# A change to a kernel

A Trainium2 kernel in raw Bass. Each change is traced through the code before it is run; then its result is given, and at the end why.

## The inputs

From the reference program:

~~~python
D_MODEL = 1024
BATCH = 1
SEQ = 1024
DEPTH = 1
HEAD_DIM = 64
BLOCK_Q = 128
NORM_EPS = 1e-6
NEG_INF = -1e30
ATTN_SCALE = HEAD_DIM ** -0.5
SWA_HEADS = 4
SWA_KV_HEADS = 2
SWA_GROUP = SWA_HEADS // SWA_KV_HEADS
SWA_WINDOW = 128
FOX_HEADS = 4
SB_HEADS = 4
DSA_HEADS = 4
IDX_HEADS = 4
IDX_DIM = 64
IDX_SCALE = IDX_DIM ** -0.5
DSA_TOPK_MAX = 256
T5_BUCKETS = 32
T5_MAX_DISTANCE = 128
T5_HEADS = SWA_HEADS + DSA_HEADS
N_BRANCHES = 4
BRANCH_WIDTH = 4 * HEAD_DIM
N_GROUPS = 4
EXPERTS_PER_GROUP = 8
N_EXPERTS = N_GROUPS * EXPERTS_PER_GROUP
EXPERT_FF = 512
TOP_K_IN_GROUP = 2
MOE_BLOCK = 128
IN_COLS = sum(IN_SPLITS)
kernel_name = 'hybrid_gated_swa_fox_stickbreak_dsa_hmoe'
_drawn_inputs = setup_inputs
def setup_inputs(seed: int = 0) -> dict:
    key = jax.random.key(seed)
    ks = jax.random.split(key, 17)
    f32 = jnp.float32
    nrm = lambda k, shp: jax.random.normal(k, shp, f32)
    return {
        'x': nrm(ks[0], (BATCH, SEQ, D_MODEL)),
        'norm_mix_g': 1.0 + 0.02 * nrm(ks[1], (DEPTH, D_MODEL)),
        'w_in': nrm(ks[2], (DEPTH, D_MODEL, IN_COLS)) * D_MODEL ** -0.5,
        'forget_bias': jax.random.uniform(ks[3], (DEPTH, FOX_HEADS), f32, 1.0, 5.0),
        'attn_sinks': 0.5 * nrm(ks[4], (DEPTH, SWA_HEADS)),
        'qk_gain': 1.0 + 0.02 * nrm(ks[5], (DEPTH, 3, 2, HEAD_DIM)),
        'w_branch': nrm(ks[6], (DEPTH, N_BRANCHES, BRANCH_WIDTH, D_MODEL)) * BRANCH_WIDTH ** -0.5,
        'w_out': nrm(ks[7], (DEPTH, D_MODEL, D_MODEL)) * D_MODEL ** -0.5,
        't5_table': 0.5 * nrm(ks[8], (T5_BUCKETS, T5_HEADS)),
        'norm_ffn_g': 1.0 + 0.02 * nrm(ks[9], (DEPTH, D_MODEL)),
        'w_router_group': nrm(ks[10], (DEPTH, D_MODEL, N_GROUPS)) * D_MODEL ** -0.5,
        'b_router_group': 0.01 * nrm(ks[11], (DEPTH, N_GROUPS)),
        'w_router_expert': nrm(ks[12], (DEPTH, D_MODEL, N_EXPERTS)) * D_MODEL ** -0.5,
        'b_router_expert': 0.01 * nrm(ks[13], (DEPTH, N_EXPERTS)),
        'w_expert_up': nrm(ks[14], (DEPTH, N_EXPERTS, D_MODEL, 2 * EXPERT_FF)) * D_MODEL ** -0.5,
        'w_expert_down': nrm(ks[15], (DEPTH, N_EXPERTS, EXPERT_FF, D_MODEL)) * EXPERT_FF ** -0.5,
    }
def setup_inputs(seed=0):
    import zlib
    import numpy as np
    out = dict(_drawn_inputs(seed))
    spreads = {}
    factors = {'attn_sinks': 200.0, 'qk_gain': 4.021, 'b_router_group': 10.437, 'b_router_expert': 3.004}
    for name, (base, spread) in spreads.items():
        noise = np.random.default_rng([zlib.crc32(name.encode()), seed]).standard_normal(out[name].shape)
        drawn = base * np.exp(spread * noise) if base else spread * noise
        out[name] = jnp.asarray(drawn.astype(out[name].dtype))
    for name, factor in factors.items():
        out[name] = (out[name] * factor).astype(out[name].dtype)
    return out
~~~

## The kernel

This version passes the check below. Parts that the changes do not touch are left out, as marked.

~~~python
from contextlib import ExitStack, contextmanager
import numpy as np
import concourse.bass as bass
from concourse import mybir
ALU = mybir.AluOpType
ACT = mybir.ActivationFunctionType
AX = mybir.AxisListType.X
F32 = mybir.dt.float32
FR = mybir.dt.float32r
BF16 = mybir.dt.bfloat16
I32 = mybir.dt.int32
U32 = mybir.dt.uint32
# ... lines 13 to 15 left out
KC = D // P
NT = T // P
HALF = 512
HD = 64
NH = 4
# ... lines 21 to 32 left out
BAND = 2 * P
# ... lines 34 to 47 left out
    def sem(name):
        made.append(nc.alloc_semaphore(name))
        return made[-1]
# ... lines 51 to 90 left out
        sem = top.enter_context(semaphores(nc))
        ring = WeightRing(nc, sem, next_address(nc))
        landed = [[sem(f"{name}_stored{s}") for s in range(2)] for name in ("x2", "h2")]
        g_stored = [sem(f"gates_stored{s}") for s in range(2)]
        with ExitStack() as mem:
            selm = mem.enter_context(nc.sbuf_tensor("selm", [P, sum(range(3, NT + 1)), P], F32))
            sel_at = {i: sum(range(3, i + 1)) for i in range(2, NT)}
            late = mem.enter_context(ExitStack())
            with ExitStack() as early:
                hT = [early.enter_context(nc.sbuf_tensor(f"hT{n}", [P, KC, T], FR)) for n in ("_hi", "_lo")]
                stream = GateStream(nc, early, early.enter_context(semaphores(nc)))
                project(nc, a, ident, hT, stream, selm, sel_at, qkh, qkl, vtok)
                slots_qk = HeadSlots(nc, late, late.enter_context(semaphores(nc)))
                select_and_gate(nc, a, hT, stream, slots_qk, selm, sel_at, qkh, qkl, gatesT, crow, t5line, g_stored)
            oh_at = next_address(nc)
            oh, ol = [mem.enter_context(nc.sbuf_tensor(f"o{n}", [P, KC, T], FR)) for n in ("_hi", "_lo")]
            mix(nc, a, ident, lg, slots_qk, selm, sel_at, oh_at, oh, ol, qkh, qkl, vtok, crow, gatesT, out, h2d, landed, ring, g_stored)
        ring.add_parts(nc, top)
        eblk = top.enter_context(nc.sbuf_tensor("eblk", [1, MAX_BLOCKS + 2], I32))
        pairs = top.enter_context(nc.sbuf_tensor("pairs", [1, 1], I32))
        route_and_experts(nc, a, ident, lg, eblk, pairs, slots, h2d, out, ring, landed)
class GateStream:
    def __init__(self, nc, c, sem):
        sb = lambda n, s, d=F32: c.enter_context(nc.sbuf_tensor(n, s, d))
        self.raw = [sb(f"gs_raw{s}", [P, KC * P]) for s in range(3)]
        self.wh = [sb(f"gs_wh{s}", [P, KC, P], FR) for s in range(2)]
        self.wl = [sb(f"gs_wl{s}", [P, KC, P], FR) for s in range(2)]
        self.fg = sb("gs_fg", [NH, T])
        self.out_parts = [sb(f"gs_out{part}", [P, T], FR) for part in ("_hi", "_lo")]
        self.banks = [c.enter_context(nc.psum_tensor(f"gs_banks{s}", [P, KC, P], F32)) for s in range(2)]
        self.w_loaded = [sem(f"gs_w_loaded{s}") for s in range(3)]
        self.stored = sem("gs_stored")
# ... lines 123 to 129 stand in the diff
FIRST_UNIT_CHUNK = 5
EARLY_ROUNDS = (QK_CHUNKS - FIRST_UNIT_CHUNK - 2) + (QK_CHUNKS - FIRST_UNIT_CHUNK - 6)
def project(nc, a, ident, hT, stream, selm, sel_at, qkh, qkl, vtok):
    outs = [t.rearrange("(c p) t -> c p t", p=P) for t in (qkh, qkl)]
    x = a["x"]
    V0, V1 = V_SIDE[0], V_SIDE[1] + EXTRA
    with_one = lambda t, w: t[:, 0:w // HD * (HD + 1)].rearrange("p (h d) -> p h d", d=HD + 1)
    with ExitStack() as c:
        sb = lambda n, s, d=F32: c.enter_context(nc.sbuf_tensor(n, s, d))
        sem = c.enter_context(semaphores(nc))
        raw, wh, wl = stream.raw, stream.wh, stream.wl
        w_loaded, w_high, w_low = stream.w_loaded, stream.w_high, stream.w_low
        xt = [sb(f"pj_x{s}", [P, D]) for s in range(3)]
        g = sb("pj_g", [P, D])
        ss = sb("pj_ss", [P, NT])
        ls = sb("pj_ls", [P, NT])
        rs = sb("pj_rs", [P, NT])
        align(nc, c, "pj_gap0")
        vh_at = next_address(nc)
        vh = sb("pj_vh", [P, KC, V0], FR)
        vl = sb("pj_vl", [P, KC, V0], FR)
        gc = sb("pj_gain", [P, QK_CHUNKS])
        heads_mean = sb("pj_heads_mean", [P, P])
        over_vh = lambda name, n, cols, d=F32: nc.alloc_sbuf_tensor_at(name, [P, cols], d, offset=vh_at + n * HALF * 4)
        sq = [over_vh(f"pj_sq{h}", h, HALF) for h in range(2)]
        sq_lo = [over_vh(f"pj_sq_lo{h}", h, HALF, FR) for h in range(2)]
        sq_hi = [over_vh(f"pj_sq_hi{h}", 2 + h, HALF, FR) for h in range(2)]
        mean_parts = over_vh("pj_mean_parts", 4, P, FR)
        rc = [sb(f"pj_rc{h}", [P, HALF]) for h in range(2)]
        ob = sb("pj_out", [P, T])
        oh, ol = stream.out_parts
        stored = stream.stored
        align(nc, c, "pj_gap1")
        iqk = sb("pj_iqk", [P, NH + 2, T], FR)
        iq, ik = iqk[:, 0:NH, :], iqk[:, NH:, :]
        small = sb("pj_small", [P, NT, EXTRA])
        iw = sb("pj_iw", [P, NT, NH])
        later = sb("pj_later", [P, P])
        top8 = [sb(f"pj_top8{s}", [P, 8]) for s in range(2)]
        r = xt[0:2]
        vh1, vl1 = (iqk[:, 3 * part:3 * part + 3, :].rearrange("p a t -> p (a t)").rearrange("p (k n) -> p k n", k=KC)[:, :, 0:V1]
                    for part in range(2))
        ps = [[c.enter_context(nc.psum_tensor(f"pj_ps{s}{h}", [P, HALF], F32)) for h in range(2)] for s in range(2)]
# ... lines 173 to 178 stand in the diff
        gain_done = sem("pj_gain_done")
        consts = sem("pj_consts")
        x_act = sem("pj_x_act")
        x_scaled = sem("pj_x_scaled")
        x_turned = sem("pj_x_turned")
        h_high = sem("pj_h_high")
        h_low = sem("pj_h_low")
        multiplied = [sem(f"pj_multiplied{h}") for h in range(2)]
        evacuated = [sem(f"pj_evacuated{h}") for h in range(2)]
        squared = sem("pj_squared")
        sq_high = sem("pj_sq_high")
        sq_low = sem("pj_sq_low")
        averaged = sem("pj_averaged")
        logged = sem("pj_logged")
        inverted = sem("pj_inverted")
        o_high = sem("pj_o_high")
        o_low = sem("pj_o_low")
        fg_turned = sem("pj_fg_turned")
        small_done = sem("pj_small_done")
        idx_loaded = sem("pj_idx_loaded")
        scored = sem("pj_scored")
        rectified = sem("pj_rectified")
        added = sem("pj_added")
        picked = sem("pj_picked")
        ones_set = sem("pj_ones_set")
        v_multiplied = sem("pj_v_multiplied")
        v_evacuated = sem("pj_v_evacuated")
        v_stored = [sem(f"pj_v_stored{s}") for s in range(2)]
        block = c.enter_context(nc.Block())
        normed = lambda k: k == DSA_K or SWA_Q <= k < SB_Q
        place_in_normed = lambda k: 0 if k == DSA_K else k - SWA_Q + 1
        evacuations = lambda chunks: chunks + 1 if chunks else 0
        v_evacuations = lambda n: n + 1 if n < NT else 2 * (n + 1) - NT
        pieces = GATE_PIECE + 2
        flat = lambda t: t.rearrange("p k n -> p (k n)")
        v_stage = [t[:, :].bitcast(F32) for t in (oh, ol)]
        v_bank = lambda n: ps[n // 2 % 2][n % 2]
        def parts_of(p):
            if p >= V_PIECES:
                c = p - V_PIECES
                return flat(wh[c % 2][:, :, :]), flat(wl[c % 2][:, :, :]), raw[p % 3][:, :]
            if p < 4:
                return flat(vh[:, 2 * p:2 * p + 2, :]), flat(vl[:, 2 * p:2 * p + 2, :]), raw[p % 3][:, 0:2 * V0]
# ... lines 222 to 227 stand in the diff
                if t >= 3:
                    sp.wait_ge(x_turned, t - 2)
# ... lines 230 to 236 stand in the diff
                    j = (p - 4) * V_ROWS
                    n = min(V_ROWS, KC - j) * V1
                    src = a["w_v1"][:, j * V1:j * V1 + n]
                elif p < GATE_PIECE:
                    src, n = a["w_qk"][p - V_PIECES], KC * P
                else:
                    src, n = a["w_gate"][p - GATE_PIECE], KC * P
                sp.dma_start(raw[p % 3][:, 0:n], src).then_inc(w_loaded[p % 3], 16)
            def store_v(n):
                half, t = divmod(n, NT)
                sp.wait_ge(v_evacuated, v_evacuations(n))
                f, w = (n_ // HD * (HD + 1) for n_ in ((0, V_SIDE[0]) if half == 0 else V_SIDE))
                sp.dma_start(vtok[t * P:(t + 1) * P, f:f + w], v_stage[n % 2][:, 0:w]).then_inc(v_stored[n % 2], 16)
            def store(k):
                sp.wait_ge(o_low, k + 1)
                for o, t in zip(outs, (oh, ol)):
                    sp.dma_start(o[k], t[:, :].bitcast(F32)).then_inc(stored, 16)
            load_x(0)
# ... lines 255 to 262 stand in the diff
            load(3)
            load_x(5)
            load(4)
            load_x(6)
            load(5)
            load_x(7)
            load(6)
            sp.dma_start(gc[:, :], a["gain_cols"]).then_inc(gain_loaded, 16)
            load(V_PIECES)
            chunks = {1: 1, 4: 2, 8: 3, 11: 4}
            for n in range(2 * NT):
                store_v(n)
                if n in chunks:
                    load(V_PIECES + chunks[n])
            for k in range(QK_CHUNKS):
                store(k)
                if V_PIECES + k + 5 < pieces:
                    load(V_PIECES + k + 5)
                if k == IDX_Q + 1:
                    sp.wait_ge(stored, 32 * (IDX_Q + 2))
                    sp.wait_ge(v_multiplied, 2 * NT)
                    for part, qk in enumerate((qkh, qkl)):
                        rows = slice(part * HD, (part + 1) * HD)
                        sp.dma_start(iq[rows, :, :].bitcast(F32), qk[IDX_Q * P:(IDX_Q + 2) * P, :].rearrange(
                            "(h d) t -> d h t", d=HD)).then_inc(idx_loaded, 16)
                        for half in range(2):
                            sp.dma_start(ik[half * HD:(half + 1) * HD, part, :].bitcast(F32),
                                         qk[IDX_K_ROW:IDX_K_ROW + HD, :]).then_inc(idx_loaded, 16)
            for s in range(2):
                sp.wait_ge(v_stored[s], 16 * NT)
        @block.gpsimd
        def _(pool):
            for t in v_stage:
                pool.memset(with_one(t, V_SIDE[0])[:, :, HD:HD + 1], 1.0).then_inc(ones_set, 1)
            pool.memset(ident[:, :], 0.0).then_inc(consts, 1)
            pool.memset(heads_mean[:, :], 0.0).then_inc(consts, 1)
            pool.memset(later[:, :], 0.0).then_inc(consts, 1)
            pool.wait_ge(consts, 3)
            pool.affine_select(out=ident[:, :], in_=ident[:, :], compare_op=ALU.not_equal, fill=1.0, base=0,
                               pattern=[[-1, P]], channel_multiplier=1).then_inc(consts, 1)
            for q in range(2):
                pool.wait_ge(consts, 4 + q)
                pool.memset(heads_mean[q * HD:(q + 1) * HD, q * HD:(q + 1) * HD], 1.0 / HD).then_inc(consts, 1)
            pool.wait_ge(consts, 6)
            pool.affine_select(out=later[:, :], in_=later[:, :], compare_op=ALU.is_ge, fill=UNSEEN, base=0,
                               pattern=[[-1, P]], channel_multiplier=1).then_inc(consts, 1)
            def low(p):
# ... lines 310 to 316 stand in the diff
            act.preload_act_table_set("natural_log_exp_and_others")
            def root(t):
                act.wait_ge(x_loaded[t % 3], 16 * (t // 3 + 1))
                act.activation(ob[:, :], xt[t % 3][:, :], ACT.Square, accum_out=ss[:, t:t + 1]).then_inc(x_act, 1)
                act.wait_ge(x_act, 3 * t + 1)
                act.activation(ls[:, t:t + 1], ss[:, t:t + 1], ACT.Ln, scale=1.0 / D, bias=EPS).then_inc(x_act, 1)
                act.wait_ge(x_act, 3 * t + 2)
                act.activation(rs[:, t:t + 1], ls[:, t:t + 1], ACT.Exp, scale=-0.5).then_inc(x_act, 1)
            def h_hi(t):
                act.wait_ge(x_turned, t + 1)
                act.activation(hT[0][:, :, t * P:(t + 1) * P], pt[t % 2][:, :, :], ACT.Copy).then_inc(h_high, 1)
            def high(p):
                act.wait_ge(w_loaded[p % 3], 16 * (p // 3 + 1))
                if p >= V_PIECES + 2:
                    act.wait_ge(multiplied[1], p - V_PIECES - 1)
                hi, _, src = parts_of(p)
                act.activation(hi, src, ACT.Copy).then_inc(w_high, 1)
            def square(k, h):
                act.wait_ge(multiplied[h], k + 1)
                if k != DSA_K:
                    act.wait_ge(averaged, place_in_normed(k) * 2 + h - 1)
                act.activation(sq[h][:, :], ps[k % 2][h][:, :], ACT.Square).then_inc(squared, 1)
            def square_high(k, h):
                n = place_in_normed(k) * 2 + h
                act.wait_ge(squared, n + 1)
                act.activation(sq_hi[h][:, :], sq[h][:, :], ACT.Copy).then_inc(sq_high, 1)
            def invert(k, h):
                n = place_in_normed(k) * 2 + h
                act.wait_ge(averaged, n + 1)
                if k != DSA_K:
                    act.wait_ge(evacuated[h], evacuations(k))
                act.activation(rc[h][:, :], nps[h], ACT.Ln, bias=EPS).then_inc(logged, 1)
                act.wait_ge(logged, n + 1)
                act.activation(rc[h][:, :], rc[h][:, :], ACT.Exp, scale=-0.5).then_inc(inverted, 1)
            def out_high(k):
                for h in range(2):
                    act.wait_ge(evacuated[h], evacuations(k + 1))
                if k:
                    act.wait_ge(stored, 32 * k)
                else:
                    for s in range(2):
                        act.wait_ge(v_stored[s], 16 * NT)
                act.activation(oh[:, :], ob[:, :], ACT.Copy).then_inc(o_high, 1)
            def relu(u):
                W = (UNITS[u][0] + 1) * P
                act.wait_ge(scored, u + 1)
                if u >= 2:
                    act.wait_ge(added, u - 1)
                act.activation(r[u % 2][:, 0:W], si[:, 0:W], ACT.Relu).then_inc(rectified, 1)
            def v_out(n):
                w = V_SIDE[n // NT]
                act.wait_ge(v_multiplied, n + 1)
                if n >= 2:
                    act.wait_ge(v_stored[n % 2], 16 * (n // 2))
                else:
                    act.wait_ge(ones_set, 2)
                act.activation(with_one(v_stage[n % 2], w)[:, :, 0:HD], v_bank(n)[:, 0:w].rearrange(
                    "p (h d) -> p h d", d=HD), ACT.Copy).then_inc(v_evacuated, 1)
# ... lines 375 to 386 stand in the diff
            for n in range(2 * NT):
                v_out(n)
                if n in after_v:
                    high(after_v[n])
            high(V_PIECES + 2)
            act.wait_ge(consts, 6)
            act.activation(mean_parts[:, :], heads_mean[:, :], ACT.Copy)
            for ck in range(1, QK_CHUNKS + 1):
                k = ck - 1
                first = (ck - FIRST_UNIT_CHUNK) * 4
                units = [u for u in range(first, first + 4) if 0 <= u < len(UNITS)]
                if normed(k):
                    square(k, 0)
                    square(k, 1)
                    square_high(k, 0)
                    square_high(k, 1)
                if ck >= 2:
                    high(V_PIECES + ck + 1)
                if units:
                    relu(units[0])
                if normed(k):
                    invert(k, 0)
                if units:
                    relu(units[1])
                if normed(k):
                    invert(k, 1)
                out_high(k)
                for u in units[2:]:
                    relu(u)
        @block.vector
        def _(dve):
            dve.wait_ge(g_loaded, 16)
            def scale_x(t):
                dve.wait_ge(x_act, 3 * t + 3)
                dve.scalar_tensor_tensor(xt[t % 3][:, :], xt[t % 3][:, :], rs[:, t:t + 1], g[:, :], ALU.mult,
                                         ALU.mult).then_inc(x_scaled, 1)
            def h_lo(t):
# ... lines 424 to 435 stand in the diff
                dve.tensor_scalar(gc[:, q:q + 2], gc[:, q:q + 2], SCALE, None, ALU.mult).then_inc(gain_done, 1)
            dve.wait_ge(gain_done, 3)
            def square_low(k, h):
                dve.wait_ge(sq_high, place_in_normed(k) * 2 + h + 1)
                dve.tensor_tensor(sq_lo[h][:, :], sq[h][:, :], sq_hi[h][:, :].bitcast(F32), ALU.subtract).then_inc(sq_low, 1)
            def evacuate(k, h):
                cols = slice(h * HALF, (h + 1) * HALF)
                dve.wait_ge(multiplied[h], k + 1)
                if h == 0 and k:
                    dve.wait_ge(o_low, k)
                if k == DSA_K:
                    dve.wait_ge(inverted, h + 1)
                    normal, plain = slice(0, HD), slice(HD, P)
                    dve.scalar_tensor_tensor(ob[normal, cols], ps[0][h][normal, :], gc[normal, k:k + 1], rc[h][normal, :],
                                             ALU.mult, ALU.mult).then_inc(evacuated[h], 1)
                    dve.tensor_scalar(ob[plain, cols], ps[0][h][plain, :], gc[plain, k:k + 1], None,
                                      ALU.mult).then_inc(evacuated[h], 1)
                elif normed(k):
                    dve.wait_ge(inverted, place_in_normed(k) * 2 + h + 1)
                    dve.scalar_tensor_tensor(ob[:, cols], ps[k % 2][h][:, :], gc[:, k:k + 1], rc[h][:, :], ALU.mult,
                                             ALU.mult).then_inc(evacuated[h], 1)
                else:
                    dve.tensor_scalar(ob[:, cols], ps[k % 2][h][:, :], gc[:, k:k + 1], None, ALU.mult).then_inc(evacuated[h], 1)
            def out_low(k):
                dve.wait_ge(o_high, k + 1)
                dve.tensor_tensor(ol[:, :], ob[:, :], oh[:, :].bitcast(F32), ALU.subtract).then_inc(o_low, 1)
            def add(u):
                i, h = UNITS[u]
                W = (i + 1) * P
                acc = selm[:, sel_at[i]:sel_at[i] + i + 1, :].rearrange("p b k -> p (b k)")
                dve.wait_ge(rectified, u + 1)
                if h == 0:
# ... lines 468 to 517 left out
        def _(pe):
            pe.wait_ge(consts, 6)
            def turn_x(t):
                pe.wait_ge(x_scaled, t + 1)
                if t >= 2:
                    pe.wait_ge(h_low, t - 1)
                for k in range(KC):
                    last = pe.transpose(pt[t % 2][:, k, :], xt[t % 3][:, k * P:(k + 1) * P], ident[:, :])
                last.then_inc(x_turned, 1)
# ... lines 527 to 541 left out
                if u == 0:
                    pe.wait_ge(idx_loaded, 96)
                    pe.wait_ge(small_done, 2)
                else:
                    pe.wait_ge(rectified, u)
                for f in range(0, (i + 1) * P, HALF):
                    n = min(HALF, (i + 1) * P - f)
                    for part in range(2):
                        last = pe.matmul(si[:, f:f + n], iq[:, h, i * P:(i + 1) * P], ik[:, part, f:f + n],
                                         start=(part == 0), stop=(part == 1))
                last.then_inc(scored, 1)
            def half(k, h, between={}):
                pe.wait_ge(w_low, V_PIECES + k + 1)
                if k >= 2:
                    pe.wait_ge(evacuated[h], evacuations(k - 1))
                else:
                    pe.wait_ge(v_evacuated, v_evacuations(2 * NT - 4 + 2 * k + h))
                cols = slice(h * HALF, (h + 1) * HALF)
                for q in range(KC):
                    out = ps[k % 2][h][:, :]
                    pe.matmul(out, wh[k % 2][:, q, :], hT[0][:, q, cols], start=(q == 0), stop=False)
                    pe.matmul(out, wh[k % 2][:, q, :], hT[1][:, q, cols], start=False, stop=False)
                    last = pe.matmul(out, wl[k % 2][:, q, :], hT[0][:, q, cols], start=False, stop=(q == KC - 1))
                    if q == KC - 1:
                        last.then_inc(multiplied[h], 1)
                    if q in between:
                        between[q]()
            def v_tile(n, halves, w, between={}):
                rows = slice(n % NT * P, (n % NT + 1) * P)
                bank = v_bank(n)
                pe.wait_ge(h_low, min(n, NT - 1) + 1)
                if n >= 4:
# ... lines 574 to 580 stand in the diff
                    if q == KC - 1:
                        last.then_inc(v_multiplied, 1)
# ... lines 583 to 590 stand in the diff
            for n in range(NT, 2 * NT):
                v_tile(n, (vh1, vl1), V1)
            half(0, 0)
            half(0, 1, {3: turn_fg})
            half(1, 0, {6: lambda: means(0, 0)})
            half(1, 1, {1: lambda: means(0, 1)})
            for k in range(2, QK_CHUNKS):
                first = (k - FIRST_UNIT_CHUNK) * 4
                hooks = [{}, {}]
                for n, u in enumerate(range(first, first + 4)):
                    if 0 <= u < len(UNITS):
                        hooks[n // 2][3 + 4 * (n % 2)] = lambda u=u: score(u)
                if normed(k - 1):
                    hooks[0][6] = lambda k=k: means(k - 1, 0)
                    hooks[1][1] = lambda k=k: means(k - 1, 1)
                for h in range(2):
                    half(k, h, hooks[h])
            pe.wait_ge(w_low, GATE_PIECE + 1)
            pe.wait_ge(rectified, len(UNITS))
            side = QK_CHUNKS % 2
            for h in range(2):
                cols = slice(h * HALF, (h + 1) * HALF)
                multiply(pe, si[:, cols], [(wh[side][:, q, :], wl[side][:, q, :]) for q in range(KC)],
                         [(hT[0][:, q, cols], hT[1][:, q, cols]) for q in range(KC)])
def select_and_gate(nc, a, hT, stream, slots, selm, sel_at, qkh, qkl, gatesT, crow, t5line, g_stored):
    with ExitStack() as c:
        sb = lambda n, s, d=F32: c.enter_context(nc.sbuf_tensor(n, s, d))
        sem = c.enter_context(semaphores(nc))
        fg = stream.fg
        fa = sb("sg_fa", [NH, T])
        fb = sb("sg_fb", [NH, T])
        fhl = sb("sg_fhl", [NH, 2, T], FR)
# ... lines 623 to 634 left out
        w_loaded, w_high, w_low = stream.w_loaded, stream.w_high, stream.w_low
# ... lines 636 to 662 left out
        def _(sp):
            def load(k):
                sp.wait_ge(w_low, GATE_PIECE + k - 2)
                sp.dma_start(raw[place(k)][:, :], a["w_gate"][k]).then_inc(w_loaded[place(k)], 16)
# ... lines 667 to 669 left out
            load(2)
# ... lines 671 to 673 left out
            load(3)
            load(4)
# ... lines 676 to 678 left out
            for k in range(NG):
                store(k)
                if k + 5 < NG:
                    load(k + 5)
# ... lines 683 to 689 left out
        def _(pool):
# ... lines 691 to 697 left out
            def low(k):
                pool.wait_ge(w_high, GATE_PIECE + k + 1)
                w2 = wh[side(k)][:, :, :].rearrange("p k n -> p (k n)")
                pool.tensor_tensor(wl[side(k)][:, :, :].rearrange("p k n -> p (k n)"), raw[place(k)][:, :],
                                   w2.bitcast(F32), ALU.subtract).then_inc(w_low, 1)
# ... lines 703 to 708 left out
            for v in range(2):
                for h in range(NH):
                    src = bass.AP(t5line.tensor, (v * NH + h) * T5_LINE, [[1, P], [1, BAND]])
                    pool.dma_start(reversed_[:, v * NH + h, :], src).then_inc(reversed_loaded, 16)
# ... lines 713 to 723 left out
            pool.wait_ge(w_low, GATE_PIECE + 9)
# ... lines 725 to 740 left out
        def _(act):
# ... lines 742 to 747 left out
            def high(k):
                act.wait_ge(w_loaded[place(k)], raw_count(k))
                act.wait_ge(gated, k * 2 - 2)
                act.activation(wh[side(k)][:, :, :], raw[place(k)][:, :].rearrange("p (k n) -> p k n", k=KC),
                               ACT.Copy).then_inc(w_high, 1)
# ... lines 753 to 760 left out
            for k in range(NG):
                if k + 2 < NG:
                    high(k + 2)
                sigmoid(k)
        @block.vector
        def _(dve):
# ... lines 767 to 776 left out
            dve.tensor_tensor(fb[:, :], fb[:, :], fa[:, :], ALU.subtract).then_inc(f_dve, 1)
# ... lines 778 to 782 left out
            dve.tensor_tensor(fhl[:, 1, :], fg[:, :], f32(fhl[:, 0, :]), ALU.subtract).then_inc(f_dve, 1)
# ... lines 784 to 788 left out
            for number, pair in enumerate(PICK_PAIRS):
                pick_rounds = TOPK // 8
                accs = [selm[:, sel_at[i]:sel_at[i] + i + 1, :].rearrange("p b k -> p (b k)") for i in pair]
                if number == 0:
                    pick_rounds -= EARLY_ROUNDS
                    dve.sem_inc(picked, 2)
# ... lines 795 to 799 left out
                with dve.Fori(0, pick_rounds) as rnd:
                    for j, acc in enumerate(accs):
                        dve.wait_ge(picked, rnd * 4 + n - 1 + j)
                        dve.sem_inc(wait_carrier, 1)
                        dve.max(top8[j][:, :], acc).then_inc(picked, 1)
                    for j, acc in enumerate(accs):
                        dve.wait_ge(picked, rnd * 4 + n + 1 + j)
                        dve.sem_inc(wait_carrier, 1)
# ... lines 808 to 813 left out
                if number == 1:
# ... lines 815 to 820 left out
                    for h in range(NH):
                        half = slice(h % 2 * BAND, (h % 2 + 1) * BAND)
                        dve.tensor_scalar(slots.t5[:, NH + h, :], tp[2 + h // 2][:, half], slots.far[:, h:h + 1], None,
                                          ALU.subtract).then_inc(tiles_made, 1)
# ... lines 825 to 829 left out
        def _(pe):
            pe.sem_inc(gated, 2)
            for k in range(NG):
                pe.wait_ge(w_low, GATE_PIECE + k + 1)
# ... lines 834 to 854 left out
class Chain:
    def __init__(self, sem):
        self.sem, self.n = sem, 0
# ... lines 858 to 860 left out
    def wait(self, engine):
        engine.wait_ge(self.sem, self.n)
# ... lines 863 to 877 left out
class HeadSlots:
# ... lines 879 to 904 left out
    def zero(self, engine, numbers):
        for s in numbers:
            for t in (self.qc, self.kl):
                engine.memset(t[s][HD:P, :].bitcast(F32), 0.0).then_inc(self.zeroed, 1)
# ... lines 909 to 928 left out
def mix(nc, a, ident, lg, slots, selm, sel_at, oh_at, oh, ol, qkh, qkl, vtok, crow, gatesT, out, h2d, landed, ring, gates_stored):
# ... lines 930 to 954 left out
    with ExitStack() as c:
        sb = lambda n, s, d=F32: c.enter_context(nc.sbuf_tensor(n, s, d))
        sem = c.enter_context(semaphores(nc))
# ... lines 958 to 1000 left out
        class Split:
            def __init__(self, name, high_at, low_at):
                self.raw = over(f"{name}_raw", [P, T], low_at)
                self.high = over(f"{name}_high", [P, T], high_at, FR)
# ... lines 1005 to 1069 left out
        def after(engine, event, u):
            if u >= 0:
                engine.wait_ge(event[u // PER_KIND], u % PER_KIND + 1)
        def after_group(engine, event, g):
            if g >= 0:
                n = groups[g][0] // PER_KIND
                engine.wait_ge(event[n], g - first_of_kind[n] + 1)
        def after_keys(engine, event, u):
            if u >= 0:
                after_group(engine, event, key_end[u] - 1)
        def after_scores_read(engine, u):
            if u < 0:
                return
            if kind_of(u) == "fox":
                after(engine, weighed, u)
            elif kind_of(u) == "sb":
                engine.wait_ge(soft, u % PER_KIND + 1)
            else:
                after(engine, shaped, u)
# ... lines 1089 to 1167 left out
        def _(pool):
# ... lines 1169 to 1175 left out
            for n in o_group.values():
                after_group(pool, copied, n)
                hi, lo, raw = o_parts(n)
                pool.tensor_tensor(lo, raw, hi.bitcast(F32), ALU.subtract).then_inc(o_low, 1)
# ... lines 1180 to 1183 left out
        def _(act):
# ... lines 1185 to 1209 left out
            def copy_turned(g, u):
# ... lines 1211 to 1213 left out
                if b is None:
                    hi, _, raw = o_parts(g)
                    act.activation(hi, flat(t_ps[g % 2]), ACT.Copy)
# ... lines 1217 to 1221 left out
            def wb_hi(k):
# ... lines 1223 to 1226 left out
                act.activation(wb[k % 2].high[:, :], wb[k % 2].raw[:, :], ACT.Copy).then_inc(wb_high, 1)
            def wo_hi(k):
                act.wait_ge(wo_loaded[k], 16)
                act.activation(wo[k].high[:, :], wo[k].raw[:, :], ACT.Copy).then_inc(wo_high, 1)
# ... lines 1231 to 1284 left out
        def _(dve):
# ... lines 1286 to 1288 left out
            def shape(u):
# ... lines 1290 to 1299 left out
                if kind == "sb":
# ... lines 1301 to 1310 left out
                    dve.tensor_tensor(X[:, 0:W], keep[u % 2][:, T - W + 1:T + 1], keep[u % 2][:, T - W:T],
                                      ALU.subtract).then_inc(done, 1)
# ... lines 1313 to 1346 left out
            def low_part(pair):
                return dve.tensor_tensor(pair.low[:, :], pair.raw[:, :], pair.high[:, :].bitcast(F32), ALU.subtract)
# ... lines 1349 to 1355 left out
            def parts(tile, k0=0, k1=KC):
# ... lines 1357 to 1364 left out
                dve.tensor_tensor(ml[s][:, k0:k1, :], here, mh[s][:, k0:k1, :].bitcast(F32), ALU.subtract).then_inc(m_low, 1)
# ... lines 1366 to 1442 left out
        def _(pe):
# ... lines 1444 to 1507 left out
            def branch_product(n):
# ... lines 1509 to 1518 left out
                weights = [(wb[k % 2].high[:, at:at + P], wb[k % 2].low[:, at:at + P]) for at in (2 * b * P, (2 * b + 1) * P)]
# ... lines 1520 to 1529 left out
            def partial(tile, k, h, first, final):
# ... lines 1531 to 1533 left out
                pe.matmul(bank, mh[s][:, k, :], wo[k].high[:, cols], start=first, stop=False)
                pe.matmul(bank, mh[s][:, k, :], wo[k].low[:, cols], start=False, stop=False)
                return pe.matmul(bank, ml[s][:, k, :], wo[k].high[:, cols], start=False, stop=final)
# ... lines 1537 to 1592 left out
class WeightRing:
    ORDER = (2, 3, 0, 1, 6, 7, 8, 9, 4, 5, 10, 11)
    def __init__(self, nc, sem, base):
# ... lines 1596 to 1600 left out
        self.w_high = sem("ex_w_high")
        self.w_low = sem("ex_w_low")
# ... lines 1603 to 1611 left out
def load_pair(sp, a, ring, slot, e, j):
    view = a["w_expert"]
    src = view[e] if isinstance(e, int) else view[bass.ds(e, 1)].rearrange("a j p f -> (a j) p f")
    sp.dma_start(ring.raw[slot][:, :, :].rearrange("p k f -> p (k f)"), src[j]).then_inc(ring.w_loaded[slot], 16)
def split_high(act, ring, slot, r):
    act.activation(ring.wh[r][:, :, :], ring.raw[slot][:, :, :], ACT.Copy).then_inc(ring.w_high, 1)
def split_low(dve, ring, slot, r):
    dve.tensor_tensor(ring.wl[r][:, :, :], ring.raw[slot][:, :, :], ring.wh[r][:, :, :].bitcast(F32),
                      ALU.subtract).then_inc(ring.w_low, 1)
def route_and_experts(nc, a, ident, lg, eblk, pairs, slots, h2d, out, ring, landed):
    with ExitStack() as c:
        sb = lambda n, s, d=F32: c.enter_context(nc.sbuf_tensor(n, s, d))
        sem = c.enter_context(semaphores(nc))
# ... lines 1625 to 1643 left out
        before = sb("rt_before", [P, P], BF16)
# ... lines 1645 to 1671 left out
        w_loaded, w_high, w_low, used = ring.w_loaded, ring.w_high, ring.w_low, ring.used
# ... lines 1673 to 1745 left out
        def _(sp):
# ... lines 1747 to 1754 left out
            def step(b, s):
                e = expert(b + 1)
                for j in range(PAIRS):
                    if j == UP_PAIRS:
                        e = expert(b)
                    sp.wait_ge(w_low, position(b, j) - RAW + 1)
# ... lines 1761 to 1765 left out
            for j in range(UP_PAIRS, PAIRS):
                sp.wait_ge(w_low, position(n * 2 + 1, j) - RAW + 1)
                load_pair(sp, a, ring, place(1, j), e, j)
        @block.vector
        def _(dve):
            dve.sem_inc(scaled, 1)
            dve.sem_inc(ring.w_low, FIRST)
# ... lines 1773 to 1794 left out
            step(dve.tensor_tensor(gs[:, :, :], g, bc(m0[:, :, :], G4), ALU.subtract))
# ... lines 1796 to 1807 left out
            step(dve.tensor_tensor(ratio[:, :, :], m2[:, :, :], m1[:, :, :], ALU.subtract))
# ... lines 1809 to 1817 left out
            step(dve.tensor_tensor(base[:, :], bend[:, :], nblk[:, :], ALU.subtract))
# ... lines 1819 to 1866 left out
            for m in range(3):
                step(dve.tensor_copy(gate_part[:, :, :, m], gates if m == 0 else gate_rest[:, :, :]))
                if m < 2:
                    step(dve.tensor_tensor(gate_rest[:, :, :], gates if m == 0 else gate_rest[:, :, :],
                                           gate_part[:, :, :, m], ALU.subtract))
            marks["gates"] = done[0]
            number_tokens(2)
            def low_in_route(p):
                dve.wait_ge(ring.w_high, p + 1)
                split_low(dve, ring, p, p % RING)
            def low(b, s, j, skipped=0):
                dve.wait_ge(w_high, position(b, j) + 1 - skipped)
                split_low(dve, ring, place(s, j), place(s, j) % RING)
            def x_lo(b, s):
                dve.wait_ge(x_high, b + 1)
                dve.tensor_tensor(xl[s][:, :, :], xp[:, :, :], xh[s][:, :, :].bitcast(F32), ALU.subtract).then_inc(x_low, 1)
# ... lines 1883 to 1886 left out
            def a_lo(b, high=ah, low=al):
                dve.wait_ge(a_high, b + 1)
                dve.tensor_tensor(low[:, 0:FC, :], ap_[:, :, :], high[:, 0:FC, :].bitcast(F32), ALU.subtract).then_inc(a_low, 1)
# ... lines 1890 to 1924 left out
        def _(pool):
# ... lines 1926 to 1953 left out
            pool.sem_inc(ring.w_loaded[0], 16)
            pool.sem_inc(ring.w_loaded[1], 16)
# ... lines 1956 to 1960 left out
            def gather(s, loads):
                pool.wait_ge(ids_x_loaded[s], loads)
                pool.sem_inc(wait_carrier, 1)
                pool.indirect_dma_start(xg[s][:, :], None, h2d[:, :],
                                        bass.IndirectOffsetOnAxis(ap=ids_x[s][:, 0:1], axis=0), **rows).then_inc(gathered[s], 16)
            def scatter(b, s, ids=None):
                pool.wait_ge(scaled, b + 2)
                pool.sem_inc(wait_carrier, 1)
# ... lines 1969 to 1996 left out
            def rows_ahead(b, s, it):
                pool.wait_ge(x_turned, b + 3)
                pool.sem_inc(wait_carrier, 1)
                gather(s, it * 16 + 16)
                pool.wait_ge(gathered[1 - s], it * 16 + 32 + 16 * s)
                pool.sem_inc(wait_carrier, 1)
                load_ids(ids_x[1 - s], b + 5, ids_x_loaded[1 - s])
            def next_list(b, s, it):
                pool.wait_ge(scattered[1 - s], it * 16 + 16 * s)
                pool.sem_inc(wait_carrier, 1)
# ... lines 2007 to 2023 left out
            pool.sem_inc(wait_carrier, 1)
            scatter(n * 2 + 1, 1)
            pool.wait_ge(scattered[1], n * 16 + 16)
            pool.sem_inc(wait_carrier, 1)
            for s in range(2):
                pool.wait_ge(gathered[s], n * 16 + 32)
                pool.sem_inc(wait_carrier, 1)
            pool.wait_ge(ids_x_loaded[0], n * 16 + 16)
            pool.sem_inc(wait_carrier, 1)
        @block.scalar
        def _(act):
            act.sem_inc(ring.w_high, FIRST)
# ... lines 2036 to 2059 left out
            def high(b, s, j, loads):
                act.wait_ge(w_loaded[place(s, j)], loads)
                act.wait_ge(used, position(b, j) - RING + 1)
                split_high(act, ring, place(s, j), place(s, j) % RING)
# ... lines 2064 to 2071 left out
            def a_hi(b, high=ah):
                act.wait_ge(a_turned, b + 1)
                act.activation(high[:, 0:FC, :], ap_[:, :, :], ACT.Copy).then_inc(a_high, 1)
# ... lines 2075 to 2089 left out
            high(0, 0, 0, 16)
            silu(0)
            high(0, 0, 1, 16)
            high(0, 0, 2, 16)
            act.wait_ge(planned, 1)
            n = trips(act)
            def trip(it):
                for s in range(2):
                    b = it * 2 + s
                    high(b, s, 3, loads(it, s))
                    a_hi(b)
                    high(b, s, 4, loads(it, s))
                    high(b, s, 5, loads(it, s))
                    x_hi(b + 2, s)
                    high(b + 1, 1 - s, 0, loads(it + s, 1 - s))
                    silu(b + 1)
                    high(b + 1, 1 - s, 1, loads(it + s, 1 - s))
                    high(b + 1, 1 - s, 2, loads(it + s, 1 - s))
# ... lines 2108 to 2111 left out
            high(n * 2, 0, 3, loads(n, 0))
            a_hi(n * 2)
            high(n * 2, 0, 4, loads(n, 0))
            high(n * 2, 0, 5, loads(n, 0))
# ... lines 2116 to 2132 left out
        def _(pe):
            pe.sem_inc(ring.used, FIRST)
# ... lines 2135 to 2170 left out
            def between(j):
                if j == 1:
                    turn_x(1, 1, 16)
# ... lines 2174 to 2176 left out
            def turn_x(b, s, gathers):
                pe.wait_ge(gathered[s], gathers)
                if not isinstance(b, int) or b > 0:
                    pe.wait_ge(x_low, b)
                for k in range(KC):
                    last = pe.transpose(xp[:, k, :], xg[s][:, k * P:(k + 1) * P], ident[:, :])
                last.then_inc(x_turned, 1)
            def products(r, banks, left, k0, j, last_pair, made=None):
                hi, lo = left
                for i in range(PAIR):
                    k = k0 + i
                    final = last_pair and i == PAIR - 1
                    for h, bank in enumerate(banks):
                        cols = slice(h * HALF, (h + 1) * HALF)
                        pe.matmul(bank, hi[:, k, :], wh[r][:, i, cols], start=(k == 0), stop=False)
                        pe.matmul(bank, hi[:, k, :], wl[r][:, i, cols], start=False, stop=False)
                        last = pe.matmul(bank, lo[:, k, :], wh[r][:, i, cols], start=False, stop=final)
# ... lines 2194 to 2196 left out
            def up(b, s, first, r0, between=None):
# ... lines 2198 to 2200 left out
                for j in range(UP_PAIRS):
                    pe.wait_ge(w_low, first + j + 1)
# ... lines 2203 to 2205 left out
            def down(b, s, between=None):
                pe.wait_ge(a_low, b + 1)
                pe.wait_ge(scaled, b + 1)
                for j in range(UP_PAIRS, PAIRS):
                    pe.wait_ge(w_low, position(b, j) + 1)
# ... lines 2211 to 2224 left out
            turn_x(0, 0, 16)
# ... lines 2226 to 2233 left out
            with pe.Fori(0, n) as it:
                for s in range(2):
                    b = it * 2 + s
                    up(b + 1, 1 - s, position(b, 0), place(s, 0), lambda j: turn_x(b + 2, s, it * 16 + 32) if j == 1 else None)
# ... lines 2238 to 2242 left out
            pe.wait_ge(w_low, position(n * 2 + 1, UP_PAIRS) + 1 - SKIPPED)
            for h, bank in enumerate((gp[:, :], upp[:, :])):
                cols = slice(h * HALF, (h + 1) * HALF)
                for k in range(FC):
                    if (h, k) == (0, PAIR):
                        pe.wait_ge(w_low, position(n * 2 + 1, UP_PAIRS + 1) + 1 - SKIPPED)
# ... lines 2249 to 2315 left out
~~~

## The check

Each version is built for the chip and then run in the instruction-level simulator with its race detector on. The run must end, and the outputs must be finite and agree with the reference within bounds. A version can fail by a data race, a semaphore race, a deadlock, NaN or inf, wrong values, a read of memory that it has not written, or a refusal by the build. The simulator fills memory that was never written with NaN and refuses most reads of bytes that still belong to an earlier tile.

## Change 1, to the kernel above

~~~diff
--- before.py
+++ after.py
@@ -123,7 +123,8 @@
         self.w_high = sem("gs_w_high")
         self.w_low = sem("gs_w_low")
 V_ROWS = 3
-V_PIECES = 4 + -(-KC // V_ROWS)
+FIRST_PIECES = 4
+V_PIECES = FIRST_PIECES + -(-KC // V_ROWS)
 GATE_PIECE = V_PIECES + QK_CHUNKS
 UNITS = [(i, h) for i in (7, 2, 6, 3, 5, 4) for h in range(NH)]
 PICK_PAIRS = ((7, 2), (6, 3), (5, 4))
@@ -173,6 +174,7 @@
         pt = stream.banks
         si = pt[0][:, :, :].rearrange("p k n -> p (k n)")
         nps = [pt[1][:, 4 * h:4 * h + 4, :].rearrange("p k n -> p (k n)") for h in range(2)]
+        first_low = sem("pj_first_low")
         x_loaded = [sem(f"pj_x_loaded{s}") for s in range(3)]
         g_loaded = sem("pj_g_loaded")
         gain_loaded = sem("pj_gain_loaded")
@@ -222,6 +224,11 @@
             j = (p - 4) * V_ROWS
             n = min(V_ROWS, KC - j)
             return vh1[:, j:j + n, :], vl1[:, j:j + n, :], raw[p % 3][:, 0:n * V1].rearrange("p (k n) -> p k n", k=n)
+        def after_low(engine, p):
+            if p < FIRST_PIECES:
+                engine.wait_ge(first_low, p + 1)
+            else:
+                engine.wait_ge(w_low, p + 1)
         @block.sync
         def _(sp):
             def load_x(t):
@@ -230,7 +237,7 @@
                 sp.dma_start(xt[t % 3][:, :], x[t]).then_inc(x_loaded[t % 3], 16)
             def load(p):
                 if p >= 3:
-                    sp.wait_ge(w_low, p - 2)
+                    after_low(sp, p - 3)
                 if p < 4:
                     src, n = a["w_v0"][p], 2 * V0
                 elif p < V_PIECES:
@@ -255,8 +262,8 @@
             sp.dma_start(g[:, :], a["norm_mix_g"].to_broadcast([P, D])).then_inc(g_loaded, 16)
             load(0)
             load_x(1)
+            load(1)
             load_x(2)
-            load(1)
             load(2)
             load_x(3)
             load_x(4)
@@ -310,7 +317,8 @@
                 pool.wait_ge(w_high, p + 1)
                 hi, lo, src = parts_of(p)
                 pool.tensor_tensor(lo, src, hi.bitcast(F32), ALU.subtract).then_inc(w_low, 1)
-            for p in range(pieces):
+            pool.sem_inc(w_low, FIRST_PIECES)
+            for p in range(FIRST_PIECES, pieces):
                 low(p)
         @block.scalar
         def _(act):
@@ -375,12 +383,13 @@
                 if n >= NT:
                     act.activation(small[:, n - NT, :], v_bank(n)[:, w:w + EXTRA], ACT.Copy).then_inc(v_evacuated, 1)
             root(0)
-            root(1)
+            high(0)
             for t in range(NT - 2):
-                if t < 4:
-                    high(t)
                 h_hi(t)
-                root(t + 2)
+                root(t + 1)
+                if t + 1 < FIRST_PIECES:
+                    high(t + 1)
+            root(NT - 1)
             h_hi(NT - 2)
             h_hi(NT - 1)
             after_v = {0: 4, 2: 5, 4: 6, 6: V_PIECES, 9: V_PIECES + 1}
@@ -424,12 +433,17 @@
                 dve.wait_ge(h_high, t + 1)
                 hi, lo = (n[:, :, t * P:(t + 1) * P] for n in hT)
                 dve.tensor_tensor(lo, pt[t % 2][:, :, :], hi.bitcast(F32), ALU.subtract).then_inc(h_low, 1)
+            def first_lo(p):
+                dve.wait_ge(w_high, p + 1)
+                hi, lo, src = parts_of(p)
+                dve.tensor_tensor(lo, src, hi.bitcast(F32), ALU.subtract).then_inc(first_low, 1)
             scale_x(0)
-            scale_x(1)
-            h_lo(0)
-            for t in range(2, NT):
+            first_lo(0)
+            for t in range(1, NT):
+                h_lo(t - 1)
                 scale_x(t)
-                h_lo(t - 1)
+                if t < FIRST_PIECES:
+                    first_lo(t)
             h_lo(NT - 1)
             dve.wait_ge(gain_loaded, 16)
             for q in (SWA_Q, FOX_Q, DSA_Q):
@@ -574,7 +588,7 @@
                     pe.wait_ge(v_evacuated, v_evacuations(n - 4))
                 for q in range(KC):
                     if n == 0 and q % 2 == 0:
-                        pe.wait_ge(w_low, q // 2 + 1)
+                        after_low(pe, q // 2)
                     pe.matmul(bank[:, 0:w], hT[0][:, q, rows], halves[0][:, q, :], start=(q == 0), stop=False)
                     pe.matmul(bank[:, 0:w], hT[0][:, q, rows], halves[1][:, q, :], start=False, stop=False)
                     last = pe.matmul(bank[:, 0:w], hT[1][:, q, rows], halves[0][:, q, :], start=False, stop=(q == KC - 1))
@@ -583,8 +597,7 @@
                     if q in between:
                         turn_x(between[q])
             turn_x(0)
-            turn_x(1)
-            turns = [{1: 2, 5: 3}, {1: 4, 5: 5}, {1: 6, 5: 7}]
+            turns = [{3: 1, 7: 2}, {3: 3, 7: 4}, {3: 5, 7: 6}, {3: 7}]
             for n in range(NT):
                 v_tile(n, (vh, vl), V0, turns[n] if n < len(turns) else {})
             pe.wait_ge(w_low, V_PIECES)
~~~

### Trace

1. The hunks, in order.
 - `FIRST_PIECES = 4`, and `V_PIECES = FIRST_PIECES + -(-KC // V_ROWS)`: constants only.
 - `first_low = sem("pj_first_low")`: a new semaphore.
 - `after_low(engine, p)`: picks `first_low` for p < 4 and `w_low` otherwise, both at p + 1.
 - `load(p)`: its wait becomes `after_low(sp, p - 3)` and guards `raw[p % 3]`.
 - SP prologue: `load(1)` moves ahead of `load_x(2)`.
 - Pool: `sem_inc(w_low, 4)`, and `low(p)` runs from p = 4 only.
 - ACT: the order of `root`, `high` and `h_hi` changes.
 - DVE: a new `first_lo(p)` writes the low half of `vh`/`vl` pieces 0 to 3, and the order of `scale_x` and `h_lo` changes.
 - PE `v_tile`: `after_low(pe, q // 2)` for n = 0.
 - PE prologue: `turn_x(1)` leaves, and `turns` becomes `[{3: 1, 7: 2}, {3: 3, 7: 4}, {3: 5, 7: 6}, {3: 7}]`.

2. Constants. With D = T = 1024 and P = 128, KC = NT = 8. `V_PIECES` = 4 + ceil(8/3) = 7, the same value as before. This hunk alters nothing else.

3. Do the counts of `w_low` stay right? Pool adds 4, then `low(4)` brings the value to 5, `low(5)` to 6 and `low(6)` to 7. `pe.wait_ge(w_low, V_PIECES)` waits for 7, as before, and `w_low, V_PIECES + k + 1` keeps its meaning. The early 4 could only mislead a wait of at most 4 on `w_low`. Those waits came from `load(3)` to `load(6)` and from the n = 0 products. All now go through `after_low` to `first_low`. The smallest remaining `w_low` wait in `load` is `load(7)`, through `after_low(sp, 4)`, at 5. The counts close.

4. Is `raw` protected? `load(3)` overwrites `raw[0]` after `first_low` >= 1. `first_lo(0)` reads `raw[0]` and increments on completion, and it waited for `w_high` >= 1, so ACT's read is done too. `load(4)`, `load(5)` and `load(6)` wait for 2, 3 and 4 in the same way. No access is left open here.

5. Are the operands of `first_lo` legal? It performs Pool's former subtraction on DVE over SBUF operands: `src` is `raw[p % 3][:, 0:2 * V0]`, and `hi` and `lo` are flat views of `vh` and `vl`. All have equal shapes, and all start at partition 0, so the quadrant warning of the Trainium skill's "VectorE: DVE Perf Modes" is not raised. The bytes come from `load(p)` and `high(p)`, both waited for through `w_high`.

6. Can the four queues progress together? Their orders by hand:
 - ACT: `root(0)`, `high(0)`; t = 0: `h_hi(0)`, `root(1)`, `high(1)`; t = 1: `h_hi(1)`, `root(2)`, `high(2)`; t = 2: `h_hi(2)`, `root(3)`, `high(3)`; and so on to t = 5 with `root(6)`; then `root(7)`, `h_hi(6)`, `h_hi(7)`.
 - DVE: `scale_x(0)`, `first_lo(0)`; t = 1: `h_lo(0)`, `scale_x(1)`, `first_lo(1)`; t = 2: `h_lo(1)`, `scale_x(2)`, `first_lo(2)`; t = 3: `h_lo(2)`, `scale_x(3)`, `first_lo(3)`; the last trip t = 7 is `h_lo(6)`, `scale_x(7)`.
 - PE: `turn_x(0)`, then `v_tile(0)` with hooks {3: 1, 7: 2}.

7. First trips. `root(0)` gives `x_act` = 3, `scale_x(0)` gives `x_scaled` = 1, and `turn_x(0)` gives `x_turned` = 1. `h_hi(0)` then gives `h_high` = 1 and `h_lo(0)` gives `h_low` = 1, which lets `v_tile(0)` start. At q = 0 it needs `first_low` >= 1, supplied by `first_lo(0)` after `high(0)`. At q = 2 it needs 2: `root(1)` and `high(1)` follow `h_hi(0)` on ACT, and the loads of x[1] and piece 1 have no wait behind them, so `first_lo(1)` runs. Then q = 3 issues its products and its hook runs `turn_x(1)`: `x_scaled` is 2, so `x_turned` reaches 2.

8. Middle of tile 0. At q = 4, `after_low(pe, 2)` needs `first_low` >= 3. `h_hi(1)` waits for `x_turned` >= 2, which is met, so `h_lo(1)`, `root(2)`, `scale_x(2)`, `high(2)` and `first_lo(2)` all run. The value becomes 3, and q = 4 and q = 5 go through.

9. At q = 6, `after_low(pe, 3)` needs `first_low` >= 4. Who supplies the fourth increment? Only `first_lo(3)`, which on DVE stands behind `h_lo(2)`. `h_lo(2)` does `dve.wait_ge(h_high, t + 1)`, that is 3. The third increment of `h_high` is `h_hi(2)`, which does `act.wait_ge(x_turned, t + 1)`, that is 3. The third increment of `x_turned` is `turn_x(2)`, and the hook `7: 2` places it on PE after the q = 7 products of the same tile, behind the q = 6 wait. `high(3)`, which `first_lo(3)` also needs, stands on ACT behind `h_hi(2)` as well.

10. Does anything break that ring? The hook test `if q in between: turn_x(between[q])` follows the matmuls of its q, so `turn_x(2)` cannot precede q = 6. The only turn ahead of the tile is `turn_x(0)`. The Trainium skill's "Trainium Architecture — The Big Picture" gives each engine its own instruction stream, synchronized only through semaphores; its "TensorE: Matmul & The Clock Gate" lets TensorE pull only LDWEIGHTS forward, while MATMULs, and a transpose is one, stay in program order. The left-out lines between `turn_x` and `score` define PE helpers and do not alter these printed calls. No other printed line increments `first_low` or `x_turned`. PE waits on DVE, DVE on ACT and ACT on PE.

11. SP at that point: `load_x(3)` and `load_x(4)` pass with `x_turned` 1 and 2, `load(3)` passes with `first_low` >= 1, and `load_x(5)` stops at `x_turned` >= 3. It joins the stall and cannot relieve it.

12. Later tiles and the remaining hooks are not reached. Nothing found before q = 6 of tile 0 races or reads unwritten bytes. The ring of step 9 depends on no timing and holds on every schedule, so the forecast is a hang in the first V tile, with `first_low` at 3 and `x_turned` at 2.

Verdict before the run: it deadlocks (chance of passing: 2 in 100).

### Result

The version deadlocked.

~~~text
DeadlockException: Deadlock detected!
simulate(): machine quiescent with 54 timeline(s) still parked — deadlock:
  core 0 I-1259: parked on SemWait { wait: SyncWait { sync_type: semaphore, id: 127, ant_name: Some("pj_first_low"), wait_mode: sem_ge_imm, wait_value: Some(4), wait_reg: None }, receive_overhead_ns: 29 }
  core 0 I-244: parked on SemWait { wait: SyncWait { sync_type: semaphore, id: 125, ant_name: Some("gs_w_high"), wait_mode: sem_ge_imm, wait_value: Some(5), wait_reg: None }, receive_overhead_ns: 35 }
[cut]
~~~

## Trying a fix

Step 9 found this fault: the PE wait on `pj_first_low` for 4 precedes the hook `7: 2`, which that fourth increment needs. Pool's `gs_w_high` wait for 5 is downstream; the message is cut. A repair can issue `turn_x(2)` before q = 6, after `turn_x(1)`; only tile 0 has this wait.

~~~diff
--- before.py
+++ after.py
@@ -598,5 +598,5 @@
                         turn_x(between[q])
             turn_x(0)
-            turns = [{3: 1, 7: 2}, {3: 3, 7: 4}, {3: 5, 7: 6}, {3: 7}]
+            turns = [{3: 1, 5: 2}, {3: 3, 7: 4}, {3: 5, 7: 6}, {3: 7}]
             for n in range(NT):
                 v_tile(n, (vh, vl), V0, turns[n] if n < len(turns) else {})
~~~

`turn_x(2)` after q = 5 needs `x_scaled` 3 and `h_low` 1, both supplied once `turn_x(1)` has run. It releases `h_hi(2)`, `h_lo(2)`, `root(3)`, `high(3)` and `first_lo(3)`, hence q = 6. Turns 3 to 7 keep their order, and each finds its scaled tile. No count or space changes. The remaining risk is a race in the DVE split or the Pool increment of 4 that the hang hid; recounting the buffer waits shows none. Chance of passing: 90 in 100.

The patched version passed the check.

The run confirms that moving `turn_x(2)` from q = 7 to q = 5 of tile 0 ends the hang, and it showed no race behind it; the patched version was not run on a chip. The patch cures the fault with no added wait. It gives up only the place after q = 7 for that turn; the split between DVE and Pool stays. The printed code shows no second place to mend.

## Why change 1 failed

The deciding rule is the code's wait graph: a wait cannot be met by work that the waiting engine issues only later. It rests on the two facts of step 10, that engines synchronize only through semaphores and that matmuls stay in program order. Before the change, hook `1: 2` issued `turn_x(2)` ahead of the q = 6 wait, and Pool formed the low parts without standing behind `h_lo`. A chip would hang too.

The trace in hindsight. The trace's forecast was right, and by the true cause. Step 9 decided it, and step 10 closed the way out by the placement of the hook after the matmuls.

The message bears out the awaited value 4, and the patched version passes with one hook moved. Step 10 touched left-out PE lines but rested on the printed calls. Step 11 also explains why SP's `load(6)`, with the same wait value, is not the parked instruction. The patched version keeps the moved subtraction and the early addition of 4 to `w_low`, so in the simulator these did no harm.

To carry over. When work is moved to another engine behind a per-tile chain, follow the increment needed by each wait on that work back through every queue, and check that no link is work that the waiting engine issues only after that wait.
